# A change to a kernel

A Trainium2 kernel in Tile. Each change is traced through the code before it is run; then its result is given, and at the end why.

## The inputs

From the reference program:

~~~python
D_MODEL = 2048
BATCH = 1
SEQ = 256
DEPTH = 1
M_HEADS = 4
M_HEAD_DIM = 256
M_WIDTH = M_HEADS * M_HEAD_DIM
M_CHUNK = 128
CONV_WIDTH = 4
A_HEADS = 8
A_HEAD_DIM = 128
A_WIDTH = A_HEADS * A_HEAD_DIM
MOBA_BLOCK = 256
MOBA_TOPK = 3
Q_BLOCK = 128
ROPE_THETA = 10000.0
D_FF = 4 * D_MODEL
NORM_EPS = 1e-6
SPLITS = (M_WIDTH, M_WIDTH, M_WIDTH, M_WIDTH, M_HEADS, M_HEADS,
          A_WIDTH, A_WIDTH, A_WIDTH, D_MODEL, D_MODEL)
IN_COLS = 4 * M_WIDTH + 2 * M_HEADS + 3 * A_WIDTH + 2 * D_MODEL
kernel_name = 'mlstm_moba_gated_hybrid_block'
_drawn_inputs = setup_inputs
def setup_inputs(seed: int = 0) -> dict:
    key = jax.random.key(seed)
    ks = jax.random.split(key, 16)
    f32 = jnp.float32
    def gain(k, n):
        return 1.0 + 0.05 * jax.random.normal(k, (DEPTH, n), f32)
    def dense(k, fan_in, fan_out):
        return jax.random.normal(k, (DEPTH, fan_in, fan_out), f32) * (fan_in ** -0.5)
    x = jax.random.normal(ks[0], (BATCH, SEQ, D_MODEL), f32)
    positions = jnp.broadcast_to(jnp.arange(SEQ, dtype=jnp.int32), (BATCH, SEQ))
    f_bias = (jnp.linspace(3.0, 6.0, M_HEADS, dtype=f32)[None, :]
              + 0.1 * jax.random.normal(ks[6], (DEPTH, M_HEADS), f32))
    return {
        'x': x,
        'positions': positions,
        'norm_mix_pre': gain(ks[1], D_MODEL),
        'w_in': dense(ks[2], D_MODEL, IN_COLS),
        'conv_w': jax.random.normal(ks[3], (DEPTH, CONV_WIDTH, 2 * M_WIDTH), f32) * (CONV_WIDTH ** -0.5),
        'conv_b': 0.01 * jax.random.normal(ks[4], (DEPTH, 2 * M_WIDTH), f32),
        'i_bias': 0.1 * jax.random.normal(ks[5], (DEPTH, M_HEADS), f32),
        'f_bias': f_bias,
        'mlstm_norm': gain(ks[7], M_WIDTH),
        'w_branch_m': dense(ks[8], M_WIDTH, D_MODEL),
        'w_branch_a': dense(ks[9], A_WIDTH, D_MODEL),
        'w_out': dense(ks[10], D_MODEL, D_MODEL),
        'norm_mix_post': gain(ks[11], D_MODEL),
        'norm_ffn_pre': gain(ks[12], D_MODEL),
        'w_up': dense(ks[13], D_MODEL, D_FF),
        'w_down': dense(ks[14], D_FF, D_MODEL),
        'norm_ffn_post': gain(ks[15], D_MODEL),
    }
def setup_inputs(seed=0):
    import zlib
    import numpy as np
    out = dict(_drawn_inputs(seed))
    spreads = {}
    factors = {'conv_b': 8.0, 'i_bias': 8.0}
    for name, (base, spread) in spreads.items():
        noise = np.random.default_rng([zlib.crc32(name.encode()), seed]).standard_normal(out[name].shape)
        drawn = base * np.exp(spread * noise) if base else spread * noise
        out[name] = __import__('jax').numpy.asarray(drawn.astype(out[name].dtype))
    for name, factor in factors.items():
        out[name] = (out[name] * factor).astype(out[name].dtype)
    return out
~~~

## The kernel

This version passes the check below.

~~~python
from contextlib import ExitStack
import concourse.bass as bass
import concourse.tile as tile
from concourse import mybir
from concourse._compat import with_exitstack
from concourse.masks import make_identity
F32 = mybir.dt.float32
F32R = mybir.dt.float32r
I32 = mybir.dt.int32
AF = mybir.ActivationFunctionType
ALU = mybir.AluOpType
AX = mybir.AxisListType
PSUM = bass.MemoryType.PSUM
P = 128
T = 256
D = 2048
KT = D // P
MH, MD = 4, 256
AH, AD = 8, 128
MW = MH * MD
AW = AH * AD
DFF = 4 * D
GW = (AW + 2 * MH) // 3
FCH = 1024
NCH = DFF // FCH
EPS = 1e-6
BIG = 3.0e38
S_POST, S_FFN, S_MN, S_CW, S_CB, S_BIAS, S_IF, S_N = 0, 16, 32, 40, 104, 120, 128, 129
INV_FREQ = (
    1.0, 0.86596435, 0.7498942, 0.64938164, 0.56234133, 0.48696753, 0.4216965, 0.36517414,
    0.31622776, 0.27384198, 0.23713736, 0.2053525, 0.17782794, 0.15399265, 0.13335215, 0.1154782,
    0.1, 0.08659643, 0.074989416, 0.064938165, 0.05623413, 0.048696753, 0.04216965, 0.03651741,
    0.03162278, 0.027384195, 0.023713736, 0.020535251, 0.017782794, 0.015399265, 0.013335215,
    0.01154782, 0.01, 0.008659643, 0.0074989423, 0.0064938166, 0.0056234132, 0.0048696753,
    0.004216965, 0.0036517414, 0.0031622779, 0.0027384197, 0.0023713738, 0.002053525,
    0.0017782794, 0.0015399265, 0.0013335214, 0.001154782, 0.001, 0.00086596434, 0.0007498942,
    0.00064938166, 0.0005623413, 0.0004869675, 0.0004216965, 0.0003651741, 0.0003162278,
    0.00027384196, 0.00023713738, 0.0002053525, 0.00017782794, 0.00015399265, 0.00013335215,
    0.00011547819,
)
TWO_PI = (6.28125, 0.0019350051879882812, 3.019813448190689e-07, 1.0253376273028358e-11)
INV_2PI = 0.15915494309189535
PI = 3.14159265358979
RND = 1.5 * 2.0 ** 23
def _order():
    o = [("av", g, u) for g in range(3) for u in range(4)]
    for h in range(AH):
        o += [("q", h), ("k", h)]
        if h % 2:
            o.append(("mv", 0, h // 2))
    light = [("mv", 1, u) for u in range(4)] + [("mo", c) for c in range(8)]
    light += [("gm", 0), ("ga", 0), ("gm", 1), ("ga", 1)]
    for h in range(MH):
        for j, n in enumerate(("mq", "mq", "mk", "mk")):
            o += [(n, 2 * h + j % 2), light[4 * h + j]]
    o += [("gm", 2), ("ga", 2), ("gm", 3), ("ga", 3)]
    for c in range(KT):
        o.append(("br", c))
        if c + 4 < KT:
            o += [("gm", c + 4), ("ga", c + 4)]
    return o
@with_exitstack
def tile_hybrid_block(ctx, tc, xT, pos, pre, small, wa, wi, wo, wu, wd, wpost, out):
    nc = tc.nc
    V, S, G, PE = nc.vector, nc.scalar, nc.gpsimd, nc.tensor
    const = ctx.enter_context(tc.tile_pool(name="const", bufs=1))
    wp = ctx.enter_context(tc.tile_pool(name="wp", bufs=1))
    tmp = ctx.enter_context(tc.tile_pool(name="tmp", bufs=2))
    tiny = ctx.enter_context(tc.tile_pool(name="tiny", bufs=4))
    pa = ctx.enter_context(tc.tile_pool(name="pa", bufs=1))
    pb = ctx.enter_context(ExitStack())
    pt = pb.enter_context(tc.tile_pool(name="pt", bufs=1))
    pacc = ctx.enter_context(tc.tile_pool(name="pacc", bufs=5, space=PSUM))
    psm = ctx.enter_context(tc.tile_pool(name="psm", bufs=3, space=PSUM))
    def t256():
        return tmp.tile([P, T], F32, name="t256", tag="t256", bufs=6)
    def acc_tile():
        return pacc.tile([P, 512], F32, name="acc", tag="acc")
    def sm_tile():
        return psm.tile([P, 512], F32, name="sm", tag="sm")
    ident = const.tile([P, P], F32, name="ident")
    ones = const.tile([P, P], F32, name="ones")
    amask = const.tile([P, 384], F32, name="amask")
    mmask = const.tile([P, 384], F32, name="mmask")
    pre_in = const.tile([P, KT], F32, name="pre_in")
    sm_in = const.tile([P, S_N], F32, name="sm_in")
    x = const.tile([P, KT, T], F32, name="x")
    rcol = const.tile([P, 2], F32, name="rcol")
    rbc = const.tile([P, T], F32, name="rbc")
    cosr = pt.tile([P, T], F32, name="cosr")
    sinr = pt.tile([P, T], F32, name="sinr")
    xw = pa.tile([P, KT, 2, T], F32R, name="xw", tag="xw")
    ha = pa.tile([P, AH, 2, T], F32R, name="ha", tag="ha")
    hm = pa.tile([P, 8, 2, T], F32R, name="hm", tag="hm")
    V.memset(ones, 1.0)
    make_identity(nc, ident)
    G.memset(amask, BIG)
    G.memset(mmask, -BIG)
    for c in (0, 2):
        cs = slice(c * P, (c + 1) * P)
        G.affine_select(out=amask[:, cs], in_=amask[:, cs], pattern=[[-1, P]],
                        compare_op=ALU.is_ge, fill=-BIG, base=0, channel_multiplier=1)
        G.affine_select(out=mmask[:, cs], in_=mmask[:, cs], pattern=[[1, P]],
                        compare_op=ALU.is_ge, fill=BIG, base=0, channel_multiplier=-1)
    def keep_warm(n):
        ps = sm_tile()
        for _ in range(n):
            tc.keep_in_program_order(
                PE.matmul(out=ps[:, 0:P], lhsT=ones, rhs=ones, start=True, stop=True))
    def raw_tile():
        return wp.tile([P, 2048], F32, name="raw", tag="raw", bufs=3)
    def load(src):
        raw = raw_tile()
        nc.sync.dma_start(out=raw[:, 0:src.shape[1]], in_=src)
        return raw
    def split(raw, pool=None, half=1024, pieces=1, between=None):
        parts = []
        for h in range(2):
            if pool is None:
                hi = wp.tile([P, 1024], F32R, name="whi", tag="whi", bufs=4)
                lo = wp.tile([P, 1024], F32R, name="wlo", tag="wlo", bufs=4)
            else:
                hi = pool.tile([P, 1024], F32R, name="ehi", tag="ehi", bufs=2)
                lo = pool.tile([P, 1024], F32R, name="elo", tag="elo", bufs=2)
            n = half // pieces
            for i in range(pieces):
                if between:
                    between(h * pieces + i)
                s = slice(i * n, (i + 1) * n)
                r = raw[:, h * half + i * n:h * half + (i + 1) * n]
                S.copy(out=hi[:, s], in_=r)
                V.tensor_tensor(out=lo[:, s], in0=r, in1=hi[:, s].bitcast(F32), op=ALU.subtract)
            parts.append((hi, lo))
        return parts
    def wk(parts, k, n):
        per = 1024 // n
        hi, lo = parts[k // per]
        s = slice((k % per) * n, (k % per + 1) * n)
        return hi[:, s], lo[:, s]
    def mm_feat(accs, units, mov, k0=0, nk=KT, after_k=None):
        for k in range(nk):
            m = mov(k)
            for acc, parts in zip(accs, units):
                hi, lo = wk(parts, k0 + k, P)
                PE.matmul(out=acc[:, 0:2 * T], lhsT=hi, rhs=m, start=k == 0, stop=False)
                PE.matmul(out=acc[:, 0:T], lhsT=lo, rhs=m[:, 0, :], start=False, stop=k == nk - 1)
            if after_k:
                after_k(k)
    def mm_tok(accs, parts, mov, kbase, start, stop, halves=(0, 1), n=512):
        for k, h in [(k, h) for k in range(4) for h in halves]:
            hi, lo = wk(parts, k, n)
            m = mov(kbase + k)
            ts = slice(h * P, (h + 1) * P)
            acc = accs[h][:, 0:n]
            PE.matmul(out=acc, lhsT=m[:, 0, ts], rhs=hi, start=start and k == 0, stop=False)
            PE.matmul(out=acc, lhsT=m[:, 1, ts], rhs=hi, start=False, stop=False)
            PE.matmul(out=acc, lhsT=m[:, 0, ts], rhs=lo, start=False, stop=stop and k == 3)
    def mm_feat_one(acc, parts, mov):
        for k in range(KT):
            m = mov(k)
            hi, lo = wk(parts, k, P)
            PE.matmul(out=acc[:, 0:T], lhsT=hi, rhs=m[:, 0, :], start=k == 0, stop=False)
            PE.matmul(out=acc[:, 0:T], lhsT=hi, rhs=m[:, 1, :], start=False, stop=False)
            PE.matmul(out=acc[:, 0:T], lhsT=lo, rhs=m[:, 0, :], start=False, stop=k == KT - 1)
    def both(acc):
        b = t256()
        S.copy(out=b, in_=acc[:, T:2 * T])
        s = t256()
        V.tensor_tensor(out=s, in0=acc[:, 0:T], in1=b, op=ALU.add)
        return s
    def split_act(dst, src, scale):
        S.activation(out=dst[:, 0, :], in_=src, func=AF.Copy, scale=scale)
        V.scalar_tensor_tensor(out=dst[:, 1, :], in0=src, scalar=scale,
                               in1=dst[:, 0, :].bitcast(F32), op0=ALU.mult, op1=ALU.subtract)
    def newton(dst, y, v, n):
        a = tiny.tile([P, n], F32, name="rs_a", tag="rs_a")
        V.scalar_tensor_tensor(out=a, in0=y, scalar=-0.5, in1=y, op0=ALU.mult, op1=ALU.mult)
        V.tensor_tensor(out=a, in0=a, in1=v, op=ALU.mult)
        V.scalar_tensor_tensor(out=dst, in0=a, scalar=1.5, in1=y, op0=ALU.add, op1=ALU.mult)
    def rsqrt(dst, v, n):
        i = tiny.tile([P, n], I32, name="rs_i", tag="rs_i")
        y = tiny.tile([P, n], F32, name="rs_y", tag="rs_y")
        V.tensor_single_scalar(out=i, in_=v.bitcast(I32), scalar=1, op=ALU.logical_shift_right)
        V.tensor_scalar(out=y.bitcast(I32), in0=i, scalar1=-1.0, scalar2=float(0x5F3759DF),
                        op0=ALU.mult, op1=ALU.add)
        for it in range(3):
            newton(dst if it == 2 else y, y, v, n)
    def rsqrt_act(dst, v, n, between=None):
        y = tiny.tile([P, n], F32, name="rs_y", tag="rs_y")
        S.activation(out=y, in_=v, func=AF.Sqrt)
        if between:
            between()
        V.reciprocal(out=y, in_=y)
        newton(dst, y, v, n)
    def col_stats(col, sq, root):
        ps = sm_tile()
        for h in range(2):
            for i, q in enumerate(sq):
                tc.keep_in_program_order(
                    PE.matmul(out=ps[:, 2 * h:2 * h + 2], lhsT=q[:, h * P:(h + 1) * P],
                              rhs=ones[:, 0:2], start=i == 0, stop=i == len(sq) - 1))
        v = tiny.tile([P, 2], F32, name="cs_v", tag="cs_v")
        V.tensor_scalar(out=v, in0=ps[:, 0:4].rearrange("p (h t) -> p h t", t=2)[:, :, 0],
                        scalar1=1.0 / D, scalar2=EPS, op0=ALU.mult, op1=ALU.add)
        root(col, v, 2)
    def bc_row(dst, col):
        ps = sm_tile()
        for h in range(2):
            PE.matmul(out=ps[:, h * P:(h + 1) * P], lhsT=col[:, h:h + 1].to_broadcast([P, P]),
                      rhs=ident, start=True, stop=True)
        S.copy(out=dst, in_=ps[:, 0:T])
    sq = tmp.tile([P, T], F32, name="sq", tag="sq", bufs=1)
    def add_square(k, src):
        if k == 0:
            S.activation(out=sq, in_=src, func=AF.Square)
        else:
            q = t256()
            S.activation(out=q, in_=src, func=AF.Square)
            V.tensor_tensor(out=sq, in0=sq, in1=q, op=ALU.add)
    def x_stats(n):
        for k in range(4 * n, 4 * n + 4):
            add_square(k, x[:, k])
        if n == 3:
            col_stats(rcol, [sq], rsqrt)
            bc_row(rbc, rcol)
    def rope_tables():
        p_i = tmp.tile([P, T], I32, name="p_i", tag="t256", bufs=6)
        nc.sync.dma_start(out=p_i, in_=pos.partition_broadcast(P))
        ang, k, kh, kl = t256(), t256(), t256(), t256()
        V.tensor_copy(out=ang, in_=p_i)
        V.tensor_scalar(out=ang, in0=ang, scalar1=sm_in[:, S_IF:S_IF + 1], scalar2=None,
                        op0=ALU.mult)
        V.tensor_scalar(out=k, in0=ang, scalar1=INV_2PI, scalar2=RND, op0=ALU.mult, op1=ALU.add)
        V.tensor_scalar(out=k, in0=k, scalar1=-RND, scalar2=None, op0=ALU.add)
        V.tensor_scalar(out=kh, in0=k, scalar1=RND * 4096, scalar2=-RND * 4096, op0=ALU.add,
                        op1=ALU.add)
        V.tensor_tensor(out=kl, in0=k, in1=kh, op=ALU.subtract)
        for c in TWO_PI:
            V.scalar_tensor_tensor(out=ang, in0=kh, scalar=-c, in1=ang, op0=ALU.mult, op1=ALU.add)
            V.scalar_tensor_tensor(out=ang, in0=kl, scalar=-c, in1=ang, op0=ALU.mult, op1=ALU.add)
        for dst, sh in ((sinr, 0.0), (cosr, PI / 2)):
            a, w = k, kh
            V.tensor_scalar(out=a, in0=ang, scalar1=sh, scalar2=None, op0=ALU.add)
            V.tensor_scalar(out=w, in0=a, scalar1=PI, scalar2=-2 * PI, op0=ALU.is_gt, op1=ALU.mult)
            V.tensor_tensor(out=a, in0=a, in1=w, op=ALU.add)
            V.tensor_scalar(out=a, in0=a, scalar1=-PI, scalar2=PI, op0=ALU.max, op1=ALU.min)
            S.activation(out=dst, in_=a, func=AF.Sin)
            V.tensor_tensor(out=dst, in0=dst, in1=rbc, op=ALU.mult)
        V.tensor_scalar(out=sinr[64:128], in0=sinr[64:128], scalar1=-1.0, scalar2=None,
                        op0=ALU.mult)
    av = pt.tile([P, 2, AW], F32, name="av", tag="t8k", bufs=1)
    mv = pt.tile([P, 2, MH, MD + 2], F32, name="mv", tag="mv", bufs=1)
    V.memset(mv[:, :, :, MD:MD + 2], 1.0)
    def t384(name):
        return pt.tile([P, 384], F32, name=name, tag="t384", bufs=4)
    def rope(acc):
        s = both(acc)
        o = pt.tile([P, T], F32, name="qka", tag="qka", bufs=4)
        r = t256()
        V.tensor_tensor(out=r[0:64], in0=s[64:128], in1=sinr[64:128], op=ALU.mult)
        V.tensor_tensor(out=r[64:128], in0=s[0:64], in1=sinr[0:64], op=ALU.mult)
        V.tensor_tensor(out=o, in0=s, in1=cosr, op=ALU.mult)
        V.tensor_tensor(out=o, in0=o, in1=r, op=ALU.add)
        return o
    def attend(h, q, k):
        ps = sm_tile()
        PE.matmul(out=ps[:, 0:P], lhsT=q[:, 0:P], rhs=k[:, 0:P], start=True, stop=True)
        PE.matmul(out=ps[:, P:3 * P], lhsT=q[:, P:T], rhs=k, start=True, stop=True)
        s = t384("att_s")
        V.tensor_tensor(out=s, in0=ps[:, 0:384], in1=amask, op=ALU.min)
        m = tiny.tile([P, 2], F32, name="att_m", tag="att_m")
        V.reduce_max(out=m[:, 0:1], in_=s[:, 0:P], axis=AX.X)
        V.reduce_max(out=m[:, 1:2], in_=s[:, P:3 * P], axis=AX.X)
        scale = float(AD) ** -0.5
        V.tensor_scalar(out=m, in0=m, scalar1=-scale, scalar2=None, op0=ALU.mult)
        p = t384("att_p")
        z = tiny.tile([P, 2], F32, name="att_z", tag="att_z")
        S.activation(out=p[:, 0:P], in_=s[:, 0:P], func=AF.Exp, bias=m[:, 0:1], scale=scale,
                     accum_out=z[:, 0:1])
        S.activation(out=p[:, P:384], in_=s[:, P:384], func=AF.Exp, bias=m[:, 1:2], scale=scale,
                     accum_out=z[:, 1:2])
        V.reciprocal(out=z, in_=z)
        S.activation(out=p[:, 0:P], in_=p[:, 0:P], func=AF.Copy, scale=z[:, 0:1])
        S.activation(out=p[:, P:384], in_=p[:, P:384], func=AF.Copy, scale=z[:, 1:2])
        pp = sm_tile()
        for b in range(3):
            PE.transpose(out=pp[:, b * P:(b + 1) * P], in_=p[:, b * P:(b + 1) * P], identity=ident)
        pT = t384("att_pT")
        S.copy(out=pT, in_=pp[:, 0:384])
        po = sm_tile()
        cs = slice(h * AD, (h + 1) * AD)
        PE.matmul(out=po[:, 0:T], lhsT=av[:, 0, cs], rhs=pT[:, 0:T], start=True, stop=False)
        PE.matmul(out=po[:, P:T], lhsT=av[:, 1, cs], rhs=pT[:, T:384], start=False, stop=True)
        S.copy(out=ha[:, h, 0, :], in_=po[:, 0:T])
        V.tensor_tensor(out=ha[:, h, 1, :], in0=po[:, 0:T], in1=ha[:, h, 0, :].bitcast(F32),
                        op=ALU.subtract)
    gr = pt.tile([4, 512], F32, name="gr")
    rows = pt.tile([4, 384], F32, name="rows")
    gtmp = pt.tile([4, 512], F32, name="gtmp")
    rc = pt.tile([P, 4, 4], F32, name="rc")
    so = {}
    def gates(pg):
        g = pt.tile([P, 2, 8], F32, name="g")
        for h in range(2):
            V.scalar_tensor_tensor(out=g[:, h, :], in0=pg[h][:, GW - 8:GW], scalar=rcol[:, h:h + 1],
                                   in1=sm_in[:, S_BIAS:S_BIAS + 8], op0=ALU.mult, op1=ALU.add)
        pr = sm_tile()
        for j in range(2):
            for h in range(2):
                PE.matmul(out=pr[0:4, (2 * j + h) * P:(2 * j + h + 1) * P],
                          lhsT=g[:, h, 4 * j:4 * j + 4], rhs=ident, start=True, stop=True)
        V.tensor_copy(out=gr, in_=pr[0:4, :])
        li, f = gr[:, 0:T], gr[:, T:2 * T]
        a, b = gtmp[:, 0:T], gtmp[:, T:2 * T]
        S.activation(out=a, in_=f, func=AF.Abs)
        S.activation(out=a, in_=a, func=AF.Exp, scale=-1.0)
        S.activation(out=a, in_=a, func=AF.Ln, bias=1.0)
        V.scalar_tensor_tensor(out=f, in0=f, scalar=0.0, in1=a, op0=ALU.min, op1=ALU.subtract)
        for h in range(2):
            hs = slice(h * P, (h + 1) * P)
            V.tensor_tensor_scan(out=b[:, hs], data0=ones[0:4, :], data1=f[:, hs], initial=0.0,
                                 op0=ALU.mult, op1=ALU.add)
        V.tensor_tensor(out=li, in0=li, in1=b, op=ALU.subtract)
        m0, m1 = rows[:, 0:P], rows[:, 2 * P:3 * P]
        V.tensor_tensor_scan(out=m0, data0=li[:, 0:P], data1=li[:, 0:P], initial=0.0,
                             op0=ALU.max, op1=ALU.max)
        mp = pt.tile([4, 1], F32, name="mp")
        V.tensor_tensor(out=mp, in0=b[:, P - 1:P], in1=m0[:, P - 1:P], op=ALU.add)
        V.tensor_tensor_scan(out=m1, data0=li[:, P:T], data1=li[:, P:T], initial=mp,
                             op0=ALU.max, op1=ALU.max)
        V.tensor_scalar(out=rows[:, P:2 * P], in0=m1, scalar1=b[:, P - 1:P], scalar2=None,
                        op0=ALU.subtract)
        V.tensor_tensor(out=f[:, 0:P], in0=b[:, 0:P], in1=m0, op=ALU.add)
        V.tensor_tensor(out=f[:, P:T], in0=b[:, P:T], in1=m1, op=ALU.add)
        pc = sm_tile()
        for j in range(4):
            PE.matmul(out=pc[:, 4 * j:4 * j + 4], lhsT=gr[:, j * P:(j + 1) * P],
                      rhs=ident[0:4, 0:4], start=True, stop=True)
        V.tensor_copy(out=rc[:, 0:2].rearrange("p a b -> p (a b)"), in_=pc[:, 0:8])
        S.activation(out=rc[:, 2:4].rearrange("p a b -> p (a b)"), in_=pc[:, 8:16], func=AF.Exp,
                     scale=-1.0)
    def conv(cb, dst, acc):
        s = both(acc)
        m = pt.tile([P, T + 4], F32, name="cv_m", tag="cv_m", bufs=2)
        V.memset(m[:, 0:4], 0.0)
        V.tensor_tensor(out=m[:, 4:], in0=s, in1=rbc, op=ALU.mult)
        o = t256()
        w = sm_in[:, S_CW + 4 * cb:S_CW + 4 * cb + 4]
        S.activation(out=o, in_=m[:, 1:T + 1], func=AF.Identity, scale=w[:, 0:1],
                     bias=sm_in[:, S_CB + cb:S_CB + cb + 1])
        for j in range(1, 4):
            V.scalar_tensor_tensor(out=o, in0=m[:, 1 + j:T + 1 + j], scalar=w[:, j:j + 1], in1=o,
                                   op0=ALU.mult, op1=ALU.add)
        t = t256()
        S.activation(out=t, in_=o, func=AF.Tanh, scale=0.5)
        V.scalar_tensor_tensor(out=dst, in0=t, scalar=1.0, in1=o, op0=ALU.add, op1=ALU.mult)
    def mo_post(c, acc):
        if c == 0:
            so["t"] = pt.tile([P, 8, T], F32, name="sig_o", tag="t8k", bufs=1)
        s = both(acc)
        V.tensor_tensor(out=s, in0=s, in1=rbc, op=ALU.mult)
        S.activation(out=so["t"][:, c], in_=s, func=AF.Tanh, scale=0.5)
    def mlstm(h, qk):
        pbc = sm_tile()
        PE.matmul(out=pbc[:, 0:384], lhsT=ident[0:4, h:h + 1].to_broadcast([4, P]), rhs=rows,
                  start=True, stop=True)
        e = t384("ml_e")
        V.scalar_tensor_tensor(out=e[:, 0:T], in0=pbc[:, 0:T], scalar=rc[:, 0, h:h + 1],
                               in1=mmask[:, 0:T], op0=ALU.subtract, op1=ALU.max)
        V.scalar_tensor_tensor(out=e[:, T:384], in0=pbc[:, T:384], scalar=rc[:, 1, h:h + 1],
                               in1=mmask[:, T:384], op0=ALU.subtract, op1=ALU.max)
        S.activation(out=e, in_=e, func=AF.Exp, scale=-1.0)
        ps = sm_tile()
        for d in range(2):
            PE.matmul(out=ps[:, 0:T], lhsT=qk[:, 2 + d, 0:P], rhs=qk[:, d, :], start=d == 0,
                      stop=d == 1)
        for d in range(2):
            PE.matmul(out=ps[:, T:384], lhsT=qk[:, 2 + d, P:T], rhs=qk[:, d, P:T], start=d == 0,
                      stop=d == 1)
        s = t384("ml_s")
        V.scalar_tensor_tensor(out=s, in0=ps[:, 0:384], scalar=0.25 * MD ** -0.5, in1=e,
                               op0=ALU.mult, op1=ALU.mult)
        hn = pt.tile([P, 2, MD + 2], F32, name="hn", tag="hn", bufs=2)
        p0 = sm_tile()
        PE.matmul(out=p0[:, 0:MD + 2], lhsT=s[:, 0:P], rhs=mv[:, 0, h, :], start=True, stop=True)
        S.copy(out=hn[:, 0], in_=p0[:, 0:MD + 2])
        p1 = sm_tile()
        PE.matmul(out=p1[:, 0:MD + 2], lhsT=s[:, P:T], rhs=mv[:, 0, h, :], start=True, stop=False)
        PE.matmul(out=p1[:, 0:MD + 2], lhsT=s[:, T:384], rhs=mv[:, 1, h, :], start=False, stop=True)
        S.copy(out=hn[:, 1], in_=p1[:, 0:MD + 2])
        den = hn[:, :, MD]
        d = tiny.tile([P, 2], F32, name="ml_d", tag="ml_d")
        V.scalar_tensor_tensor(out=d, in0=den, scalar=-1.0, in1=den, op0=ALU.mult, op1=ALU.max)
        V.tensor_tensor(out=d, in0=d, in1=rc[:, 2:4, h], op=ALU.max)
        V.reciprocal(out=d, in_=d)
        v = tiny.tile([P, 2], F32, name="ml_v", tag="ml_v")
        for t in range(2):
            j = t256()
            S.activation(out=j, in_=hn[:, t, 0:MD], func=AF.Square, scale=d[:, t:t + 1],
                         accum_out=v[:, t:t + 1])
        V.tensor_scalar(out=v, in0=v, scalar1=1.0 / MD, scalar2=EPS, op0=ALU.mult, op1=ALU.add)
        r = tiny.tile([P, 2], F32, name="ml_r", tag="ml_r")
        rsqrt(r, v, 2)
        V.tensor_tensor(out=r, in0=r, in1=d, op=ALU.mult)
        for t in range(2):
            S.activation(out=hn[:, t, 0:MD], in_=hn[:, t, 0:MD], func=AF.Copy,
                         scale=r[:, t:t + 1])
        return hn
    def mlstm_out(h, hn):
        for vt in range(2):
            c = 2 * h + vt
            pT = sm_tile()
            for t in range(2):
                PE.transpose(out=pT[:, t * P:(t + 1) * P], in_=hn[:, t, vt * P:(vt + 1) * P],
                             identity=ident)
            y, z = t256(), t256()
            S.activation(out=y, in_=pT[:, 0:T], func=AF.Copy,
                         scale=sm_in[:, S_MN + c:S_MN + c + 1])
            V.scalar_tensor_tensor(out=z, in0=so["t"][:, c], scalar=1.0, in1=y, op0=ALU.add,
                                   op1=ALU.mult)
            split_act(hm[:, c], z, 0.5)
    steps = []
    def feat_step(src, mov, post, after_k=None):
        st = {}
        def mm(units):
            st["a"] = [acc_tile() for _ in units]
            mm_feat(st["a"], units, mov, after_k=after_k)
        steps.append((src if isinstance(src, list) else [src], mm, lambda: post(*st["a"])))
    def xmov(k):
        return xw[:, k]
    tok_acc = {}
    def tok_step(src, name, grp, u, evac, n=512):
        def mm(units):
            if u == 0:
                tok_acc[name] = [acc_tile(), acc_tile()]
            mm_tok(tok_acc[name], units[0], xmov, 4 * u, u == 0, u == 3, n=n)
        def post():
            if u == 3:
                for h in range(2):
                    evac(grp, h, tok_acc[name][h])
        steps.append(([src], mm, post))
    def av_evac(grp, h, acc):
        n = min(GW, AW - grp * GW)
        S.activation(out=av[:, h, grp * GW:grp * GW + n], in_=acc[:, 0:n], func=AF.Copy,
                     scale=rcol[:, h:h + 1])
        if grp == 2:
            pg.append(acc)
    def mv_evac(grp, h, acc):
        for j in range(2):
            S.activation(out=mv[:, h, 2 * grp + j, 0:MD], in_=acc[:, j * MD:(j + 1) * MD],
                         func=AF.Copy, scale=rcol[:, h:h + 1])
    gt = {}
    mg = {}
    pool = {}
    pg = []
    first_av = []
    qka = {}
    qkm = {}
    heads = {}
    def gate_post(name, acc):
        s = both(acc)
        V.tensor_tensor(out=s, in0=s, in1=rbc, op=ALU.mult)
        g = pa.tile([P, T], F32, name="gt", tag="gt", bufs=8)
        S.activation(out=g, in_=s, func=AF.Tanh, scale=0.5)
        gt[name] = g
    def branch_step(src, c):
        st = {}
        def mm(units):
            st["a"], st["m"] = acc_tile(), acc_tile()
            mm_feat([st["a"]], units, lambda k: ha[:, k], k0=0, nk=8)
            mm_feat([st["m"]], units, lambda k: hm[:, k], k0=8, nk=8)
        def post():
            if c == 0:
                pb.close()
                pool["mg"] = pb.enter_context(tc.tile_pool(name="pmg", bufs=1))
            y = []
            for n in "am":
                s = both(st[n])
                V.scalar_tensor_tensor(out=s, in0=gt.pop(("g" + n, c)), scalar=1.0, in1=s,
                                       op0=ALU.add, op1=ALU.mult)
                y.append(s)
            V.tensor_tensor(out=y[0], in0=y[0], in1=y[1], op=ALU.add)
            if c % 2 == 0:
                mg[c // 2] = pool["mg"].tile([P, 2, 2, T], F32R, name=f"mg{c // 2}")
            split_act(mg[c // 2][:, c % 2], y[0], 0.5)
        steps.append(([src], mm, post))
    def conv_post(n, c, acc):
        h, j = c // 2, c % 2 + (2 if n == "mk" else 0)
        if j == 0:
            qkm[h] = pt.tile([P, 4, T], F32, name="qkm", tag="qkm", bufs=2)
        conv(c + (8 if n == "mk" else 0), qkm[h][:, j], acc)
        if j == 3:
            heads[h] = mlstm(h, qkm.pop(h))
    def rope_post(n, h, acc):
        qka[n] = rope(acc)
        if n == "k":
            attend(h, qka.pop("q"), qka.pop("k"))
    def then(f, *args):
        src, mm, post = steps[-1]
        def both_posts():
            post()
            f(*args)
        steps[-1] = (src, mm, both_posts)
    for i, (n, *a) in enumerate(_order()):
        if n == "av":
            evac = av_evac if a[0] else (lambda g, h, acc: first_av.append((g, h, acc)))
            tok_step(wa[i], n, a[0], a[1], evac, n=GW)
            if 0 < 4 * a[0] + a[1] < 5:
                then(x_stats, 4 * a[0] + a[1] - 1)
            if a == [1, 0]:
                then(lambda: [av_evac(*f) for f in first_av])
            if a == [1, 1]:
                then(rope_tables)
            if a == [2, 3]:
                then(lambda: gates(pg))
        elif n == "mv":
            tok_step(wi[i - 12], n, a[0], a[1], mv_evac)
        elif n in ("q", "k"):
            feat_step(wi[i - 12], xmov, lambda acc, n=n, h=a[0]: rope_post(n, h, acc))
        elif n == "mo":
            feat_step(wi[i - 12], xmov, lambda acc, c=a[0]: mo_post(c, acc))
        elif n in ("mq", "mk"):
            feat_step(wi[i - 12], xmov, lambda acc, n=n, c=a[0]: conv_post(n, c, acc))
        elif n in ("gm", "ga"):
            feat_step(wi[i - 12], xmov, lambda acc, n=n, c=a[0]: gate_post((n, c), acc))
        else:
            branch_step(wi[i - 12], a[0])
        done = {("mo", 1): 0, ("mo", 5): 1, ("ga", 0): 2, ("ga", 2): 3}.get((n, *a))
        if done is not None:
            then(lambda h=done: mlstm_out(h, heads.pop(h)))
    late = {}
    def mgmov(k):
        return mg[k // 2][:, k % 2]
    def mix_post(c, acc):
        if c == 0:
            late["mixw"] = pa.tile([P, KT, T], F32, name="mixw", tag="ha")
        s = both(acc)
        S.activation(out=late["mixw"][:, c], in_=s, func=AF.Copy,
                     scale=sm_in[:, S_POST + c:S_POST + c + 1])
        add_square(c, s)
        if c == 0:
            S.activation(out=tiny.tile([P, 2], F32, name="warm", tag="warm"), in_=sq[:, 0:2],
                         func=AF.Sqrt)
    def last_mix():
        acc, c = late["acc"], KT - 1
        q = t256()
        S.activation(out=q, in_=acc[:, 0:T], func=AF.Square)
        S.activation(out=late["mixw"][:, c], in_=acc[:, 0:T], func=AF.Copy,
                     scale=sm_in[:, S_POST + c:S_POST + c + 1])
        keep_warm(3)
        col_stats(rcol, [sq, q], rsqrt_act)
        keep_warm(6)
        bc_row(rbc, rcol)
        keep_warm(6)
    def residual():
        mixw = late["mixw"]
        hw = late["hw"] = pa.tile([P, KT, 2, T], F32R, name="hw", tag="xw")
        pin = tc.keep_in_program_order
        for k in range(KT + 3):
            if k < KT:
                pin(V.tensor_tensor(out=mixw[:, k], in0=mixw[:, k], in1=rbc, op=ALU.mult))
            if 0 < k <= KT:
                j = k - 1
                pin(V.tensor_tensor(out=x[:, j], in0=x[:, j], in1=mixw[:, j], op=ALU.add))
                S.activation(out=hw[:, j, 0], in_=x[:, j], func=AF.Copy,
                             scale=sm_in[:, S_FFN + j:S_FFN + j + 1])
                late["sq", j] = t256()
                S.activation(out=late["sq", j], in_=x[:, j], func=AF.Square)
            if k > 2:
                j = k - 3
                pin(V.scalar_tensor_tensor(
                    out=hw[:, j, 1], in0=x[:, j], scalar=sm_in[:, S_FFN + j:S_FFN + j + 1],
                    in1=hw[:, j, 0].bitcast(F32), op0=ALU.mult, op1=ALU.subtract))
    for c in range(KT - 1):
        feat_step(wo[c], mgmov, lambda acc, c=c: mix_post(c, acc))
    def mm_last(units):
        late["acc"] = acc_tile()
        mm_feat_one(late["acc"], units[0], mgmov)
    steps.append(([wo[KT - 1]], mm_last, last_mix))
    def open_mlp():
        pb.close()
        pool["f"] = pb.enter_context(tc.tile_pool(name="pf", bufs=1))
        x1 = late["x1"] = pa.tile([P, 2, D], F32, name="x1", tag="ha")
        late["y"] = pa.tile([P, 2, D], F32, name="y", tag="hm")
        late["wp"] = pool["f"].tile([P, D], F32, name="wp_bc")
        nc.sync.dma_start(out=late["wp"], in_=wpost.partition_broadcast(P))
        late["ssq"] = pool["f"].tile([P, 2, 4], F32, name="ssq")
        for k0 in range(0, KT, 4):
            for h in range(2):
                ps = sm_tile()
                for j in range(4):
                    PE.transpose(out=ps[:, j * P:(j + 1) * P], in_=x[:, k0 + j, h * P:(h + 1) * P],
                                 identity=ident)
                S.copy(out=x1[:, h, k0 * P:(k0 + 4) * P], in_=ps)
    ut = {}
    def up_post(j, i, acc):
        s = both(acc)
        V.tensor_tensor(out=s, in0=s, in1=rbc, op=ALU.mult)
        r = t256()
        V.scalar_tensor_tensor(out=r, in0=s, scalar=0.0, in1=s, op0=ALU.max, op1=ALU.mult)
        if i % 4 == 0:
            ut[j, i // 4] = pool["f"].tile([P, 4, 2, T], F32R, name="ut", tag="ut", bufs=4)
        split_act(ut[j, i // 4][:, i % 4], r, 1.0)
    def x1_squares(k):
        if k == 0:
            late["ss"] = [sm_tile(), sm_tile()]
        q = late.pop(("sq", k))
        for h in range(2):
            PE.matmul(out=late["ss"][h][:, 0:2], lhsT=q[:, h * P:(h + 1) * P], rhs=ones[:, 0:2],
                      start=k == 0, stop=k == KT - 1)
    def first_up(*accs):
        v = tiny.tile([P, 2], F32, name="cs_v", tag="cs_v")
        for h in range(2):
            V.tensor_scalar(out=v[:, h:h + 1], in0=late["ss"][h][:, 0:1], scalar1=1.0 / D,
                            scalar2=EPS, op0=ALU.mult, op1=ALU.add)
        rsqrt_act(rcol, v, 2)
        bc_row(rbc, rcol)
        open_mlp()
        for i, acc in enumerate(accs):
            up_post(0, i, acc)
    def hmov(k):
        return late["hw"][:, k]
    def down_step(j, e, v):
        def mm(units):
            if v == 0:
                tok_acc["d"] = [acc_tile(), acc_tile()]
            mm_tok(tok_acc["d"], units[0], umov(j), 4 * v, v == 0, v == 1)
        def post():
            if v == 0:
                return
            y = late["y"]
            es = slice(e * 512, (e + 1) * 512)
            for h in range(2):
                if j == 0:
                    S.copy(out=y[:, h, es], in_=tok_acc["d"][h])
                elif j < NCH - 1:
                    V.tensor_tensor(out=y[:, h, es], in0=tok_acc["d"][h], in1=y[:, h, es],
                                    op=ALU.add)
                else:
                    last_sum(h, e, tok_acc["d"][h])
                    last_scale(h, e)
        steps.append(([wd[8 * j + 2 * e + v]], mm, post))
    def umov(j):
        return lambda k: ut[j, k // 4][:, k % 4]
    def last_sum(h, e, acc):
        y = late["y"][:, h, e * 512:(e + 1) * 512]
        add = V.tensor_tensor(out=y, in0=acc, in1=y, op=ALU.add)
        q = pool["f"].tile([P, 512], F32, name="q512", tag="q512", bufs=1)
        S.activation(out=q, in_=y, func=AF.Square, accum_out=late["ssq"][:, h, e:e + 1])
        return add
    def last_scale(h, e):
        es = slice(e * 512, (e + 1) * 512)
        y = late["y"][:, h, es]
        V.tensor_tensor(out=y, in0=y, in1=late["wp"][:, es], op=ALU.mult)
    def last_step():
        j, e = NCH - 1, 3
        def mm(units):
            late["acc"] = [acc_tile(), acc_tile()]
            for h in range(2):
                for v in range(2):
                    mm_tok(late["acc"], units[v], umov(j), 4 * v, v == 0, v == 1, halves=(h,))
        def post():
            x1, y = late["x1"], late["y"]
            pin = tc.keep_in_program_order
            es = slice(e * 512, (e + 1) * 512)
            part, v, r, yw = [], [], [], []
            for h in range(2):
                p = tiny.tile([P, 1], F32, name="f_p", tag="f_p")
                V.reduce_sum(out=p, in_=late["ssq"][:, h, 0:3], axis=AX.X)
                V.tensor_scalar(out=p, in0=p, scalar1=1.0 / D, scalar2=EPS, op0=ALU.mult,
                                op1=ALU.add)
                part.append(p)
                v.append(tiny.tile([P, 1], F32, name="f_v", tag="f_v"))
                r.append(tiny.tile([P, 1], F32, name="f_r", tag="f_r"))
                yw.append(pool["f"].tile([P, 512], F32, name=f"yw{h}"))
            def total(h):
                pin(last_sum(h, e, late["acc"][h]))
                pin(V.tensor_tensor(out=yw[h], in0=y[:, h, es], in1=late["wp"][:, es],
                                    op=ALU.mult))
            def rstd(h, between):
                pin(V.tensor_scalar(out=v[h], in0=late["ssq"][:, h, 3:4], scalar1=1.0 / D,
                                    scalar2=part[h], op0=ALU.mult, op1=ALU.add))
                rsqrt_act(r[h], v[h], 1, between)
            def write(h, b):
                bs = slice(b * 512, (b + 1) * 512)
                src = yw[h] if b == e else y[:, h, bs]
                pin(V.scalar_tensor_tensor(out=x1[:, h, bs], in0=src, scalar=r[h],
                                           in1=x1[:, h, bs], op0=ALU.mult, op1=ALU.add))
                nc.sync.dma_start(out=out[h * P:(h + 1) * P, bs], in_=x1[:, h, bs])
            total(0)
            rstd(0, lambda: None)
            write(0, 0)
            total(1)
            write(0, 1)
            rstd(1, lambda: write(0, 2))
            for b in range(4):
                write(1, b)
            write(0, 3)
        steps.append(([wd[8 * j + 6], wd[8 * j + 7]], mm, post))
    for j in range(NCH + 1):
        for i in range(8 if j < NCH else 0):
            if j == 0 and i < 3:
                if i == 0:
                    feat_step([wu[0], wu[1], wu[2]], hmov, first_up, after_k=x1_squares)
            else:
                feat_step(wu[8 * j + i], hmov, lambda a, j=j, i=i: up_post(j, i, a))
        for e in range(4 if j > 0 else 0):
            if j == NCH and e == 3:
                last_step()
                break
            for v in range(2):
                down_step(j - 1, e, v)
    def start_load(i, raw):
        for q in range(4):
            k = 4 * i + q
            nc.sync.dma_start(out=x[:, k:k + 1], in_=xT[:, k:k + 1])
            if k == 0:
                nc.scalar.dma_start(out=pre_in, in_=pre)
            nc.sync.dma_start(out=raw[:, q * GW:(q + 1) * GW], in_=wa[i, :, q * GW:(q + 1) * GW])
    def split_x(k):
        split_act(xw[:, k], x[:, k], pre_in[:, k:k + 1])
    keep_warm(8)
    raws = {}
    units = {}
    for i in range(len(steps) + 1):
        if i < len(steps):
            src = steps[i][0]
            if i < 4:
                if i == 3:
                    nc.sync.dma_start(out=sm_in, in_=small)
                raws[i] = raw_tile()
                start_load(i, raws[i])
                units[i] = [split(raws.pop(i), half=2 * GW, pieces=2,
                                   between=lambda q, i=i: split_x(4 * i + q))]
            elif len(src) < 3:
                units[i] = [split(load(s), half=s.shape[1] // 2) for s in src]
            else:
                third = split(load(src[2]), pool["mg"])
                _, mm, post = steps[i - 1]
                mm(units.pop(i - 1))
                post()
                units[i] = [split(load(s)) for s in src[:2]] + [third]
                residual()
                continue
        if i and i - 1 in units:
            _, mm, post = steps[i - 1]
            mm(units.pop(i - 1))
            post()
def _layout(inputs):
    import numpy as np
    def a(n):
        return np.asarray(inputs[n])
    w = a("w_in")[0]
    o = np.cumsum([0, MW, MW, MW, MW, MH, MH, AW, AW, AW, D, D])
    def feat(m):
        k, c = m.shape
        return m.reshape(k // P, P, c // P, P).transpose(2, 1, 0, 3).reshape(c // P, P, k)
    def tok(m, n=512):
        k, c = m.shape
        return (m.reshape(k // 512, 4, P, c // n, n).transpose(3, 0, 2, 1, 4)
                .reshape(-1, P, 4 * n))
    mq, mk, mv, mo, mi, mf, aq, ak, av, gm, ga = (w[:, o[i]:o[i + 1]] for i in range(11))
    br = np.concatenate([feat(a("w_branch_a")[0]), feat(a("w_branch_m")[0])], axis=2)
    wa = tok(np.concatenate([av, mi, mf], axis=1), GW)
    units = {"mv": tok(mv).reshape(2, 4, P, 2048),
             "q": feat(aq), "k": feat(ak), "mq": feat(mq), "mk": feat(mk), "mo": feat(mo),
             "gm": feat(gm), "ga": feat(ga), "br": br}
    wi = np.stack([units[n][tuple(i)] for n, *i in _order()[12:]])
    wd = a("w_down")[0]
    wd = np.concatenate([tok(wd[j * FCH:(j + 1) * FCH]) for j in range(NCH)])
    def col(v):
        return v.reshape(-1, P).T
    cw = a("conv_w")[0].reshape(4, 16, P).transpose(2, 1, 0).reshape(P, 64)
    bias = np.broadcast_to(np.concatenate([a("i_bias")[0], a("f_bias")[0]]), (P, 8))
    invf = np.array(INV_FREQ * 2, np.float32)[:, None]
    small = np.concatenate(
        [col(a("norm_mix_post")[0]), col(a("norm_ffn_pre")[0]),
         col(a("mlstm_norm")[0]), cw, col(a("conv_b")[0]), bias, invf], axis=1)
    xT = a("x")[0].reshape(T, KT, P).transpose(2, 1, 0)
    arrays = [xT, a("positions")[0], col(a("norm_mix_pre")[0]), small, wa, wi, feat(a("w_out")[0]),
              feat(a("w_up")[0]), wd, a("norm_ffn_post")[0]]
    return [np.ascontiguousarray(v) for v in arrays]
_NAMES = ("xT", "pos", "pre", "small", "wa", "wi", "wo", "wu", "wd", "wpost")
def kernel(**inputs):
    import numpy as _np
    import concourse.bacc as _bacc
    import concourse.tile as _tile
    from concourse import mybir as _mybir
    from concourse.bass_utils import run_bass_kernel_spmd as _run
    nc = _bacc.Bacc("TRN2", target_bir_lowering=False, num_devices=1)
    arrays, args = {}, []
    for name, v in zip(_NAMES, _layout(inputs)):
        arrays[f"in_{name}_dram"] = v
        args.append(nc.dram_tensor(f"in_{name}_dram", v.shape, _mybir.dt.from_np(v.dtype),
                                   kind="ExternalInput").ap())
    args.append(nc.dram_tensor("out_0_dram", (T, D), F32, kind="ExternalOutput").ap())
    with _tile.TileContext(nc, schedule_with_timeline_sim=True) as tc:
        tile_hybrid_block(tc, *args)
    r = _run(nc, [arrays], core_ids=[0])
    return _np.asarray(r.results[0]["out_0_dram"]).reshape(1, T, D)
~~~

## The check

Each version is built for the chip and then run in the instruction-level simulator with its race detector on. The run must end, and the outputs must be finite and agree with the reference within bounds. A version can fail by a data race, a semaphore race, a deadlock, NaN or inf, wrong values, a read of memory that it has not written, or a refusal by the build. The simulator fills memory that was never written with NaN and refuses most reads of bytes that still belong to an earlier tile. Tile gives a tile its slot at its first write; tiles of one tag take their slots in the order in which the code first writes them, while other ready work may be reordered; a deadlock over slots is found when the kernel is built.

## Change 1, to the kernel above

~~~diff
--- before.py
+++ after.py
@@ -20,7 +20,7 @@
 MW = MH * MD
 AW = AH * AD
 DFF = 4 * D
-GW = (AW + 2 * MH) // 3
+GW, GS = (512, 260, 260), (0, 512, 772)
 FCH = 1024
 NCH = DFF // FCH
 EPS = 1e-6
@@ -302,7 +302,7 @@
     def gates(pg):
         g = pt.tile([P, 2, 8], F32, name="g")
         for h in range(2):
-            V.scalar_tensor_tensor(out=g[:, h, :], in0=pg[h][:, GW - 8:GW], scalar=rcol[:, h:h + 1],
+            V.scalar_tensor_tensor(out=g[:, h, :], in0=pg[h][:, GW[2] - 8:GW[2]], scalar=rcol[:, h:h + 1],
                                    in1=sm_in[:, S_BIAS:S_BIAS + 8], op0=ALU.mult, op1=ALU.add)
         pr = sm_tile()
         for j in range(2):
@@ -440,8 +440,8 @@
                     evac(grp, h, tok_acc[name][h])
         steps.append(([src], mm, post))
     def av_evac(grp, h, acc):
-        n = min(GW, AW - grp * GW)
-        S.activation(out=av[:, h, grp * GW:grp * GW + n], in_=acc[:, 0:n], func=AF.Copy,
+        n = min(GW[grp], AW - GS[grp])
+        S.activation(out=av[:, h, GS[grp]:GS[grp] + n], in_=acc[:, 0:n], func=AF.Copy,
                      scale=rcol[:, h:h + 1])
         if grp == 2:
             pg.append(acc)
@@ -504,10 +504,10 @@
     for i, (n, *a) in enumerate(_order()):
         if n == "av":
             evac = av_evac if a[0] else (lambda g, h, acc: first_av.append((g, h, acc)))
-            tok_step(wa[i], n, a[0], a[1], evac, n=GW)
-            if 0 < 4 * a[0] + a[1] < 5:
-                then(x_stats, 4 * a[0] + a[1] - 1)
-            if a == [1, 0]:
+            tok_step(wa[i, :, 0:4 * GW[a[0]]], n, a[0], a[1], evac, n=GW[a[0]])
+            if 2 <= 4 * a[0] + a[1] < 6:
+                then(x_stats, 4 * a[0] + a[1] - 2)
+            if a == [1, 1]:
                 then(lambda: [av_evac(*f) for f in first_av])
             if a == [1, 1]:
                 then(rope_tables)
@@ -716,7 +716,8 @@
             nc.sync.dma_start(out=x[:, k:k + 1], in_=xT[:, k:k + 1])
             if k == 0:
                 nc.scalar.dma_start(out=pre_in, in_=pre)
-            nc.sync.dma_start(out=raw[:, q * GW:(q + 1) * GW], in_=wa[i, :, q * GW:(q + 1) * GW])
+            nc.sync.dma_start(out=raw[:, q * 512:(q + 1) * 512],
+                              in_=wa[i, :, q * 512:(q + 1) * 512])
     def split_x(k):
         split_act(xw[:, k], x[:, k], pre_in[:, k:k + 1])
     keep_warm(8)
@@ -730,7 +731,7 @@
                     nc.sync.dma_start(out=sm_in, in_=small)
                 raws[i] = raw_tile()
                 start_load(i, raws[i])
-                units[i] = [split(raws.pop(i), half=2 * GW, pieces=2,
+                units[i] = [split(raws.pop(i), pieces=2,
                                    between=lambda q, i=i: split_x(4 * i + q))]
             elif len(src) < 3:
                 units[i] = [split(load(s), half=s.shape[1] // 2) for s in src]
@@ -761,7 +762,10 @@
                 .reshape(-1, P, 4 * n))
     mq, mk, mv, mo, mi, mf, aq, ak, av, gm, ga = (w[:, o[i]:o[i + 1]] for i in range(11))
     br = np.concatenate([feat(a("w_branch_a")[0]), feat(a("w_branch_m")[0])], axis=2)
-    wa = tok(np.concatenate([av, mi, mf], axis=1), GW)
+    ag = np.concatenate([av, mi, mf], axis=1)
+    wa = np.zeros((12, P, 2048), np.float32)
+    for g in range(3):
+        wa[4 * g:4 * g + 4, :, :4 * GW[g]] = tok(ag[:, GS[g]:GS[g] + GW[g]], GW[g])
     units = {"mv": tok(mv).reshape(2, 4, P, 2048),
              "q": feat(aq), "k": feat(ak), "mq": feat(mq), "mk": feat(mk), "mo": feat(mo),
              "gm": feat(gm), "ga": feat(ga), "br": br}
~~~

### Trace

1. The hunks in order.
   - Constants: `GW, GS = (512, 260, 260), (0, 512, 772)` replaces the scalar 344. Three av groups now have widths 512, 260, 260 and start columns 0, 512, 772.
   - `gates`: reads `pg[h][:, GW[2] - 8:GW[2]]`, columns 252:260 of the group 2 PSUM accumulator.
   - `av_evac`: reads `acc[:, 0:n]`, writes `av[:, h, GS[grp]:GS[grp] + n]`.
   - Step builder: the source becomes `wa[i, :, 0:4 * GW[a[0]]]`, `n=GW[a[0]]`; `x_stats` moves to steps 2 to 5; the held group 0 evacuation moves to step [1, 1].
   - `start_load`: four pieces of 512 columns into `raw` (tag raw, 3 slots).
   - Startup `split`: `half` becomes its default 1024, `pieces=2` (tags whi and wlo, 4 slots each).
   - `_layout`: `wa` is a zero-filled (12, 128, 2048) array, with 4*GW[g] columns filled per group.

2. Names. Is a scalar use of `GW` left over? The old uses were in `gates`, `av_evac`, the av branch, `start_load`, the startup `split`, and `_layout`; every one is rewritten with an index or a literal. `GS` is module level and is read in `av_evac` and `_layout`. No leftover arithmetic on a tuple remains.

3. Layout. `ag` has 1024 + 4 + 4 = 1032 columns, and the groups cover 0:512, 512:772, 772:1032, exactly 1032. For g=0, `tok` reshapes (2048, 512) to (4, 4, 128, 1, 512) and ends at (4, 128, 2048). For g=1, it ends at (4, 128, 1040), matching `:4 * GW[g]` = 1040. Inside a row the order is k = 0, 1, 2, 3, each 260 wide. The host data is consistent.

4. `av_evac` and `gates`. Group 0: n = min(512, 1024) = 512, into av 0:512. Group 1: n = min(260, 512) = 260, into 512:772. Group 2: n = min(260, 252) = 252, into 772:1024. The gate columns mi, mf are ag 1024:1032, that is 252:260 of group 2, which is what `gates` reads. Widths and bounds agree.

5. PSUM. Does n=512 fit? `acc[:, 0:512]` is 2048 bytes, one whole bank; the Trainium skill's PSUM page gives 512 fp32 as the limit for one matmul output. The acc tag has 5 slots. Group 0 holds two until step [1, 1], group 1 takes two at step [1, 0], total 4. Group 2 asks for two at step [2, 0], after the group 0 evacuation at [1, 1]. No slot cycle arises.

6. Order of the posts at [1, 1]. Index 5 satisfies `2 <= 5 < 6`, so `then(x_stats, 3)` is attached first; it runs `col_stats(rcol, ...)` and `bc_row(rbc, rcol)`. Next comes `then(lambda: [av_evac(*f) for f in first_av])`, which reads `rcol`; then `rope_tables`, which reads `rbc`. `first_av` was filled by the post of [0, 3]. Indices 2, 3, 4, 5 give n = 0, 1, 2, 3, so all 16 x tiles are squared. Group 1 evacuates at [1, 3], later than `rcol`. Every read is preceded by its writer.

7. Startup split, steps 0 to 3. `start_load` writes raw columns 0:2048 in four pieces. `split` has half 1024, pieces 2, so n = 512: h=0 covers hi 0:512 and 512:1024 from raw 0:1024; h=1 the same from raw 1024:2048. `between` gets 0, 1, 2, 3. With n=512, `wk` has per = 1024 // 512 = 2: k=0 part 0 0:512, k=1 part 0 512:1024, k=2 part 1 0:512, k=3 part 1 512:1024. All written, all correct.

8. Step 4, the first trip with width 260. The source is `wa[4, :, 0:1040]`, `len(src)` is 1, so `split(load(s), half=s.shape[1] // 2)` gives half = 520. `load` writes raw 0:1040. In `split`, pieces = 1 and n = 520: `S.copy(out=hi[:, s], in_=r)` writes hi 0:520 in each of two tiles, and the subtraction writes lo 0:520. Part 0 then holds k = 0 and 1, part 1 holds k = 2 and 3. Columns 520:1024 of all four tiles have no writer.

9. Does `wk` read the same packing? `per = 1024 // n` with n = 260 is 3, not 2. With the old width, 1024 // 344 = 2, which matched half = 688 = 2*344. Now:
   - k=0: part 0, columns 0:260, written.
   - k=1: part 0, columns 260:520, written.
   - k=2: `parts[2 // 3]` = part 0, slice (2 % 3)*260 = 520:780, beyond the 520 written.
   - k=3: `parts[1]`, columns 0:260, which holds the weights of k=2, not k=3.

   So `PE.matmul(out=acc, lhsT=m[:, 0, ts], rhs=hi, ...)` for k=2 reads hi 520:780, and the third matmul reads lo 520:780, bytes that this tile never received.

10. What lies in those bytes? The whi and wlo tags have 4 slots each. Steps 0 to 3 created 8 tiles of each tag, all written 0:1024. The step 4 tiles are the 9th and 10th, so their slots are reused and columns 520:780 still hold an earlier tile's values. Those bytes still belong to the earlier tile, and the check refuses such a read. They are not fresh NaN memory. The range 520:780 stays inside the 1024-column tile, so it is not a shape refusal when the slice is built.

11. Is there any writer that could fill 520:780 meanwhile? The only writes to `hi` and `lo` of tags whi and wlo are in `split`, limited by `n = half // pieces`. Nothing else writes them. The same read recurs for steps 4 to 11, k=2 each time, for both halves h. Were the read allowed, k=3 would also multiply the wrong weights, giving wrong av and gate values.

12. Remaining places. Later units have 2048-column sources: half 1024 and per = 2 or 8, unchanged. The DMA sizes of `start_load` stay inside raw and inside the zero-padded `wa`. The 260-wide moving operand is below the 512 limit, and a 260-element start is 1040 bytes, aligned to 4.

13. Weighing. The certain fault is the mismatch between `half=s.shape[1] // 2` (2 blocks per part) and `per = 1024 // n` (3 blocks per part) from step 4 on. It occurs on every schedule: first as a read of 520:780 that still belongs to an earlier tile, and only behind that as the wrong weights for k=3. No race, slot cycle or build rule was found that comes earlier. The forecast is a refused stale read in the first group 1 matmuls at k=2.

Verdict before the run: it reads memory that it has not written, or goes out of bounds (chance of passing: 3 in 100).

### Result

The version read memory that it had not written, or went out of bounds.

~~~text
RuntimeError: Attempt to read data for sbuf tensor whi_333 (id: 51) accessed memory that's potentially conflicting with
  - whi_223 (line 120, id: 38)
~~~

## Trying a fix

Steps 9 and 10 found it: `whi_333` (id 51) is the tile read past its 520 written columns, and `whi_223` (line 120, id 38) the earlier owner of those bytes. `wk` must count two blocks per part for width 260, matching `split`'s half.

~~~diff
--- before.py
+++ after.py
@@ -134,5 +134,5 @@
         return parts
     def wk(parts, k, n):
-        per = 1024 // n
+        per = 8 if n == P else 2
         hi, lo = parts[k // per]
         s = slice((k % per) * n, (k % per + 1) * n)
~~~

With width 260, k=2 and k=3 now take part 1 at 0:260 and 260:520, all written. Widths 512 and 128 keep 2 and 8 blocks per part, so other products stay the same. No tile or slot is added. The first full run of group 1 and 2 values, with the moved evacuation and statistics, is the remaining risk; steps 3 to 6 hold on recount, so it looks small. Chance of passing: 92 in 100.

The patched version passed the check.

The pass confirms that the changed count cures the fault and that nothing behind it fails the check; the patched version was not run on a chip. Nothing of the change is given up and no order is added. "`wk` must count two blocks" holds only while `split` keeps its half of 520; repacking there was also open. No other place needs mending: the remaining units are 128 or 512 wide.

## Why change 1 failed

A reader has to derive its block address from the packing that the writer used, here two blocks per part of a four-block source. The rule on foreign bytes comes from the check; the addressing comes from the code.

In the passing kernel the same floor division agreed with the writer: 1024 // 344 is 2 and half was 688 = 2*344. A chip (not run) would be harmed too: k=2 would use stale weights and k=3 those of k=2.

The trace in hindsight. The forecast was right, and steps 8 to 10 decided it. The second fault named in step 9, k=3 taking the weights of k=2, was never reached in the failing run; in the patched version `per` is 2 for width 260, so it is gone as well. A deadlock over slots is found when the kernel is built, and the failing version got through its build, so that run already bears out the slot argument of step 5. It stopped too early to test the order argument of step 6, with which the pass of the patched version agrees.

To carry over. When a block width changes in a kernel that packs blocks into fixed-size tiles, compare the blocks per tile the writer stores with the count the reader derives by floor division, for each new width; 1024 // 344 is 2 but 1024 // 260 is 3.
